# A change to a kernel

A Trainium2 kernel in Tile. Each change is traced through the code before it is run; then its result is given, and at the end why.

## The inputs

From the reference program:

~~~python
D_MODEL = 1024
BATCH = 1
SEQ = 512
DEPTH = 1
SSM_GROUP_CH = 16
SSM_WIDTH = D_MODEL // 2
SSM_GROUPS = SSM_WIDTH // SSM_GROUP_CH
SSM_STATE = 64
DT_MIN = 1e-3
DT_MAX = 1e-1
GMLP_WIDTH = D_MODEL // 2
GMLP_HEADS = 8
GMLP_HEAD_DIM = GMLP_WIDTH // GMLP_HEADS
CHUNK = 128
PROJ_WIDTH = SSM_WIDTH + 2 * GMLP_WIDTH + 2 * D_MODEL
N_EXPERTS = 32
TOP_K = 4
D_EXPERT = D_MODEL
SWIGLU_LIMIT = 7.0
SWIGLU_ALPHA = 1.702
ROUTE_BLOCK = 128
N_MOD = 6
EPS = 1e-6
kernel_name = 'hybrid_s5_gmlp_moe_block'
_first_inputs = setup_inputs
_narrow_inputs = setup_inputs
~~~

The reference program's inputs, by name, type and shape:

~~~text
x: float32 [1, 512, 1024]
c: float32 [1, 1024]
ada_w: float32 [1, 1024, 6144]
ada_b: float32 [1, 6144]
norm1_g: float32 [1, 1024]
w_in: float32 [1, 1024, 3584]
ssm_a_re: float32 [1, 32, 64]
ssm_a_im: float32 [1, 32, 64]
ssm_log_dt: float32 [1, 32]
ssm_b_re: float32 [1, 32, 64, 16]
ssm_b_im: float32 [1, 32, 64, 16]
ssm_c_re: float32 [1, 32, 16, 64]
ssm_c_im: float32 [1, 32, 16, 64]
ssm_d: float32 [1, 512]
ssm_glu_w: float32 [1, 512, 512]
ssm_glu_b: float32 [1, 512]
w_branch_a: float32 [1, 512, 1024]
gmlp_ln_g: float32 [1, 512]
gmlp_ln_b: float32 [1, 512]
gmlp_ws: float32 [1, 8, 128, 128]
gmlp_bs: float32 [1, 8, 128]
w_branch_b: float32 [1, 512, 1024]
w_out: float32 [1, 1024, 1024]
norm2_g: float32 [1, 1024]
router_w: float32 [1, 1024, 32]
router_b: float32 [1, 32]
moe_w_in: float32 [1, 32, 1024, 2048]
moe_b_in: float32 [1, 32, 2048]
moe_w_out: float32 [1, 32, 1024, 1024]
moe_b_out: float32 [1, 32, 1024]
final_g: float32 [1024]
~~~

## The kernel

This version passes the check below. Parts that the changes do not touch are left out, as marked.

~~~python
import math
from contextlib import ExitStack, nullcontext
import concourse.bass as bass
import concourse.tile as tile
from concourse import mybir
from concourse.bass import ds
from concourse._compat import with_exitstack
F32 = mybir.dt.float32
F32R = mybir.dt.float32r
BF16 = mybir.dt.bfloat16
I32 = mybir.dt.int32
U32 = mybir.dt.uint32
AF = mybir.ActivationFunctionType
OP = mybir.AluOpType
MAGIC = 12582912.0
TWO_PI_A = 6.28125
TWO_PI_B = 0.0019350051879882812
TWO_PI_C = 2.0 * math.pi - TWO_PI_A - TWO_PI_B
INV_TWO_PI = 1.0 / (2.0 * math.pi)
LN2_A = 0.693359375
LN2_B = math.log(2.0) - LN2_A
EPS = 1e-6
RSQRT_MAGIC = 1597463007.0
S, D = 512, 1024
NE, TOPK, DE = 32, 4, 1024
SLOT = 32
LAST = 384
NBMAX = S // SLOT
LIMIT, ALPHA = 7.0, 1.702
def dap(src, offset, dims):
    return bass.AP(tensor=src.tensor, offset=src.offset + offset, ap=dims)
@with_exitstack
def tile_hybrid_block(ctx: ExitStack, tc: tile.TileContext, x, c, ada_w, ada_b, norm1_g, w_in,
                      ssm_a_re, ssm_a_im, ssm_log_dt, ssm_b_re, ssm_b_im, ssm_c_re, ssm_c_im,
                      ssm_d, ssm_glu_w, ssm_glu_b, w_branch_a, gmlp_ln_g, gmlp_ln_b, gmlp_ws,
                      gmlp_bs, w_branch_b, w_out, norm2_g, router_w, router_b, moe_w_in,
                      moe_b_in, moe_w_out, moe_b_out, final_g, out, dbg=None, upto=99, nh=20, n_exp=NE, pf=(8, 8, 8, 10, 12)):
    nc = tc.nc
    v, sc, pe, gp = nc.vector, nc.scalar, nc.tensor, nc.gpsimd
    PS = bass.MemoryType.PSUM
    const = ctx.enter_context(tc.tile_pool(name="const", bufs=1))
    big = ctx.enter_context(tc.tile_pool(name="big", bufs=nh))
    dram = ctx.enter_context(tc.tile_pool(name="dram", bufs=1, space=bass.MemoryType.DRAM))
    front = ExitStack()
    sm = front.enter_context(tc.tile_pool(name="sm", bufs=1))
    sst = ExitStack()
    ssm = sst.enter_context(tc.tile_pool(name="ssm", bufs=1, side="right"))
    wst = ExitStack()
    wsp = wst.enter_context(tc.tile_pool(name="wsp", bufs=3))
    psg = front.enter_context(tc.tile_pool(name="psg", bufs=4, space=PS))
    psm = front.enter_context(tc.tile_pool(name="psm", bufs=4, space=PS))
    def H(shape, dt=F32, name="h"):
        return big.tile(shape, dt, tag="H", name=name)
    def G():
        return psg.tile([128, 512], F32, tag="g", name="g")
    def M():
        return psm.tile([128, 512], F32, tag="m", name="m")
    def dump(name, ap):
        if dbg is not None and name in dbg:
            gp.dma_start(dbg[name], ap)
    jp = sm.tile([128, 128], I32, name="jp")
    gp.iota(jp, pattern=[[1, 128]], base=0, channel_multiplier=-1)
    ident = const.tile([128, 128], F32, name="ident")
    v.tensor_scalar(ident, jp, 0.0, None, op0=OP.is_equal)
    halfpi = const.tile([128, 1], F32, name="halfpi")
    v.memset(halfpi, math.pi / 2)
    iota_c = sm.tile([128, 128], F32, name="iota_c")
    gp.iota(iota_c, pattern=[[1, 128]], base=0, channel_multiplier=0,
            allow_small_or_imprecise_dtypes=True)
    ET = mybir.EngineType
    ordered = tc.manual_schedule(engines={ET.PE, ET.DVE, ET.Activation, ET.Pool})
    ordered.__enter__()
    sy = nc.sync
    rt, sml = ssm.tile([128, 128], F32, name="rt"), ssm.tile([128, 34], F32, name="sml")
    rows, cR = sm.tile([64, 128], F32, name="rows"), sm.tile([8, 128], F32, name="cR")
# ... lines 76 to 86 left out
    def quarter_rows(src, offset):
        t = wsp.tile([128, 256], F32, tag="rb", bufs=3, name="rb")
        gp.dma_start(t, dap(src, offset, [[256, 4], [0, 32], [1, 256]]))
        return t
    def ada_load(vec):
        t = []
        for kk in range(4):
            w = H([128, 2, 1024], name="adaw")
            sy.dma_start(w, dap(ada_w, 2 * kk * 128 * 6144 + vec * 1024,
                                [[6144, 128], [128 * 6144, 2], [1, 1024]]))
            t.append(w)
        return t
    def wload(src, width, k0, col):
        w = H([128, 4, 512], name="wraw")
        sy.dma_start(w, dap(src, k0 * 128 * width + col, [[width, 128], [128 * width, 4], [1, 512]]))
        return w
    def wloads(src, width, K, col):
        return [wload(src, width, k0, col) for k0 in range(0, K, 4)]
# ... lines 105 to 130 left out
    def rsqrt_steps(dst, ms, pool, n):
        t = pool.tile([128, n], F32, tag="rs_t", bufs=2, name="rs_t")
        u = pool.tile([128, n], F32, tag="rs_u", bufs=2, name="rs_u")
        yield v.tensor_scalar(t, ms, EPS, None, op0=OP.add)
        yield v.tensor_scalar(dst.bitcast(I32), t.bitcast(I32), -0.5, RSQRT_MAGIC, op0=OP.mult, op1=OP.add)
        for _ in range(3):
            yield v.tensor_mul(u, dst, dst)
            yield v.tensor_mul(u, u, t)
            yield v.tensor_scalar(u, u, -0.5, 1.5, op0=OP.mult, op1=OP.add)
            yield v.tensor_mul(dst, dst, u)
    def rsqrt_of(dst, ms, pool, n):
        for _ in rsqrt_steps(dst, ms, pool, n):
            pass
    def split(dst_hi, dst_lo, src, lo=v):
        sc.activation(dst_hi, src, AF.Copy)
        lo.tensor_sub(dst_lo, src, dst_hi)
    later = []
    class Later:
        def __init__(self, engine):
            self.engine = engine
        def __getattr__(self, op):
            return lambda *a, **k: later.append(lambda: getattr(self.engine, op)(*a, **k))
    lv, ls = Later(v), Later(sc)
    def later_run(n):
        for f in later[:n]:
            f()
        del later[:n]
    def tt(shape, name):
        return ssm.tile([128] + list(shape), F32, name=name)
# ... lines 160 to 165 left out
    cT = sm.tile([128, 8], F32, name="cT")
    sc.activation(cT, cps[:, 0:8], AF.Silu)
    vecs = sm.tile([128, 36], F32, name="vecs")
    b0_c, b1_c, g1_c = vecs[:, 0:8], vecs[:, 8:16], vecs[:, 16:24]
    glu_bc, bs_c = vecs[:, 24:28], vecs[:, 28:36]
    are, aim = cols[:, 0:16], cols[:, 16:32]
# ... lines 172 to 186 left out
    ki = ssm.tile([128, 16], I32, name="ki")
# ... lines 188 to 193 left out
    def reduce_angle(dst, src, kt):
        lv.tensor_scalar(kt, src, INV_TWO_PI, MAGIC, op0=OP.mult, op1=OP.add)
        lv.tensor_scalar(kt, kt, MAGIC, None, op0=OP.subtract)
        lv.scalar_tensor_tensor(dst, kt, -TWO_PI_A, src, op0=OP.mult, op1=OP.add)
        lv.scalar_tensor_tensor(dst, kt, -TWO_PI_B, dst, op0=OP.mult, op1=OP.add)
        lv.scalar_tensor_tensor(dst, kt, -TWO_PI_C, dst, op0=OP.mult, op1=OP.add)
        lv.tensor_scalar(dst, dst, -math.pi, math.pi, op0=OP.max, op1=OP.min)
# ... lines 201 to 217 left out
    LB = tt([2, 4, 16], "LB")
    LC = tt([2, 4, 16], "LC")
# ... lines 220 to 223 left out
    def cmul(dr, di, ar, ai, br, bi, p, q):
        lv.tensor_mul(p, ar, br)
        lv.tensor_mul(q, ai, bi)
        lv.tensor_sub(dr, p, q)
        lv.tensor_mul(p, ar, bi)
        lv.tensor_mul(q, ai, br)
        lv.tensor_add(di, p, q)
# ... lines 231 to 253 left out
    CB = tt([2, 4, 16], "CB")
# ... lines 255 to 268 left out
    ssq8, ssq = sm.tile([128, 2, 4], F32, name="ssq8"), sm.tile([128, 4], F32, name="ssq")
# ... lines 270 to 274 left out
    cTr = sm.tile([128, 8, 32], F32, name="cTr")
# ... lines 276 to 278 left out
    rstd1 = sm.tile([128, 4], F32, name="rstd1")
# ... lines 280 to 288 left out
    def ada_vec(vec, w):
        ps = M()
        for k in range(8):
            for q in range(4):
                pe.matmul(ps[32 * q:32 * q + 32, 0:256], cTr[:, k, :],
                          w[k // 2][:, k % 2, 256 * q:256 * q + 256], start=(k == 0), stop=(k == 7))
        return ps
    def to_cols(row, name):
        ps = M()
        for j in range(2):
            pe.transpose(ps[:, 128 * j:128 * j + 128], row[:, 128 * j:128 * j + 128], ident)
        col = sm.tile([128, 8], F32, name=name)
        v.tensor_copy(col.rearrange("p (q j) -> p q j", j=2),
                      ps[:, 0:256].rearrange("p (j q r) -> p q j r", j=2, q=4)[:, :, :, 0])
        return col
    splits, split_done = [], [0]
    def product(acts, channel_major, evac, raws, lo=gp):
        P = dict(acts=acts, cm=channel_major, evac=evac, ws={}, base=len(splits), n=len(acts) // 2)
        for kp in range(P["n"]):
            splits.append((P, kp, raws[kp // 2][:, 2 * (kp % 2):2 * (kp % 2) + 2, :], lo))
        return P
    def split_to(n):
        for P, kp, raw, lo in splits[split_done[0]:n]:
            whi = wsp.tile([128, 2, 512], F32R, tag="whi", name="whi")
            wlo = wsp.tile([128, 2, 512], F32R, tag="wlo", name="wlo")
            split(whi, wlo, raw, lo)
            P["ws"][kp] = (whi, wlo)
        split_done[0] = max(split_done[0], min(n, len(splits)))
# ... lines 317 to 330 left out
    def step(P, kp, ahead=2, bank=G):
        if kp == 0:
            P["ps"] = [bank() for _ in range(4)]
        split_to(P["base"] + kp + 1 + ahead)
        for m in range(4):
            block(P, kp, m)
    def steps(P, ahead=2, bank=G):
        for kp in range(P["n"]):
            step(P, kp, ahead, bank)
    def expand(dre, dim, coef, xre, xim, tmp, k0, neg):
        def cc(i):
            return coef[:, i, :, k0:k0 + 4].rearrange("p t k -> p k t").unsqueeze(3).to_broadcast([128, 4, 4, 16])
        def xx(a_):
            return a_[:, k0:k0 + 4].unsqueeze(2).to_broadcast([128, 4, 4, 16])
# ... lines 345 to 352 left out
        else:
            v.tensor_add(im, im, p)
        for d, s_ in ((dre, re), (dim, im)):
            for g in range(2):
                dv = d.rearrange("p k (t g h) -> p k t g h", t=4, g=2)
                sc.activation(dv[64 * g:64 * g + 64, :, :, g, :], s_[64 * g:64 * g + 64], AF.Copy)
    def operators_b(qd):
        expand(Be[qd][0], Be[qd][1], CB, bre, bim, ex[qd][:, 1], 4 * qd, False)
    def transposed_b(qd):
        for a_ in range(2):
            ps = M()
            for j in range(4):
                pe.transpose(ps[:, 128 * j:128 * j + 128], Be[qd][a_][:, j], ident)
            sc.activation(BT[a_][:, 4 * qd:4 * qd + 4].rearrange("p a b -> p (a b)"), ps, AF.Copy)
    def t2(shape=(128, 512), name="t2"):
        return wsp.tile(list(shape), F32, tag="t2", bufs=2, name=name)
# ... lines 369 to 371 left out
    us = dram.tile([512, 4, 128], F32, name="us")
    zs = dram.tile([128, 16, 128], F32, name="zs")
    uT = []
    def evac_u(m, ps):
        if m == 0:
            uT.append(H([128, 4, 4, 128], name="uT"))
        sc.activation(uT[0][:, m], ps.rearrange("p (c t) -> p t c", t=4), AF.Copy)
        if m % 2:
            nc.scalar.dma_start(us[128 * m - 128:128 * m + 128].rearrange("(m p) t c -> p m t c", p=128),
                                uT[0][:, m - 1:m + 1])
# ... lines 382 to 385 left out
    a1, sh1 = sm.tile([128, 8], F32, name="a1"), sm.tile([128, 8], F32, name="sh1")
# ... lines 387 to 406 left out
    def h_in(k):
        hps[k] = ps = M()
        for i in range(4):
            pe.transpose(ps[:, 128 * i:128 * i + 128], xt[i // 2][:, i % 2, 128 * k:128 * k + 128], ident)
    def h_low():
        if low[0]:
            v.tensor_sub(*low[0])
        low[0] = None
    def h_out(k):
        h32 = t2(name="h32")
        v.tensor_scalar(h32, hps[k], a1[:, k:k + 1], sh1[:, k:k + 1], op0=OP.mult, op1=OP.add)
        sc.activation(hT[k][0], h32, AF.Copy)
        h_low()
        low[0] = (hT[k][1], h32, hT[k][0])
# ... lines 421 to 452 left out
    BT = [H([128, 16, 128], name="BT") for _ in range(2)]
# ... lines 454 to 489 left out
    CC = [H([128, 16, 128], name="CC") for _ in range(2)]
    IM = H([128, 16, 4, 32], name="IM")
# ... lines 492 to 524 left out
    U = H([128, 16, 128], name="U")
    for t in range(4):
        sy.dma_start(U[32 * t:32 * t + 32], dap(us, 128 * t, [[512, 32], [32 * 512, 16], [1, 128]]))
    pidx = ssm.tile([128, 4], F32, name="pidx")
    pi = sm.tile([128, 2], I32, name="pi")
# ... lines 530 to 554 left out
    def scan_in(qd):
# ... lines 556 to 575 left out
        ss = wsp.tile([128, 2, 4, 129], F32, tag="ss", bufs=1, name="ss")
# ... lines 577 to 588 left out
    def scan_out(qd):
        k0, ss = 4 * qd, state[qd]
        ps = M()
        for j in range(4):
            o = ps[:, 128 * j:128 * j + 128]
            pe.matmul(o, IM[:, k0 + j].rearrange("p a b -> p (a b)"), U[:, k0 + j], start=True, stop=False)
            pe.matmul(o, CC[0][:, k0 + j], ss[:, 0, j, 0:128], start=False, stop=False)
            pe.matmul(o, CC[1][:, k0 + j], ss[:, 1, j, 0:128], start=False, stop=True)
        zq = U[:, k0:k0 + 4]
        sc.activation(zq.rearrange("p a b -> p (a b)"), ps, AF.Gelu_apprx_tanh)
        nc.scalar.dma_start(zs[:, k0:k0 + 4], zq)
    sig = {}
    def gate(g, half, raws, lo=gp):
        sig[g, half] = t = H([128, 4, 512], name="sig")
        return product(hT, True, lambda m, ps, t=t: sc.activation(t[:, m], ps, AF.Sigmoid), raws, lo)
# ... lines 604 to 625 left out
    rows4 = dram.tile([4, 1024], F32, name="rows4")
    def ada_row(vec, r, w, col=None):
        rb_ = quarter_rows(ada_b, 1024 * vec)
        ps = ada_vec(vec, w)
        rv = t2(name="rv")[:, 0:256]
        if vec == 4:
            g2_ = quarter_rows(norm2_g, 0)
            v.scalar_tensor_tensor(rv, ps[:, 0:256], 1.0, rb_, op0=OP.add, op1=OP.add)
            v.tensor_mul(rv, rv, g2_)
        else:
            v.tensor_add(rv, ps[:, 0:256], rb_)
        gp.dma_start(dap(rows4, 1024 * r, [[256, 4], [1, 256]]), rv[0:128:32, :])
        return to_cols(rv, col) if col else None
# ... lines 639 to 646 left out
    bst, mv = sm.tile([128, 4, 6], F32, name="bst"), sm.tile([128, 4, 2], F32, name="mv")
# ... lines 648 to 651 left out
    rstdv = sm.tile([128, 4], F32, name="rstdv")
# ... lines 653 to 692 left out
    def branch_b(half):
        t = sig[1, half]
        return product(umT, True, lambda m, ps: v.tensor_mul(t[:, m], ps, t[:, m]), raw_b[half])
# ... lines 696 to 707 left out
    def evac_glu(m, ps):
        t = t2(name="gs")
        sc.activation(t, ps, AF.Sigmoid, bias=glu_bc[:, m:m + 1])
        v.tensor_mul(zt[:, m], t, zt[:, m])
        sc.activation(ahi[:, m], zt[:, m], AF.Copy)
        if low[0]:
            v.tensor_sub(*low[0])
        low[0] = (alo[:, m], zt[:, m], ahi[:, m])
        if m == 3:
            v.tensor_sub(*low[0])
            low[0] = None
# ... lines 719 to 746 left out
    mc = ctx.enter_context(tc.tile_pool(name="mc", bufs=1, side="right", reuse_waits="tile"))
# ... lines 748 to 758 left out
    qsel = mc.tile([128, 3, 128], F32, bufs=1, name="qsel")
    esel = mc.tile([128, 16], F32, bufs=1, name="esel")
# ... lines 761 to 768 left out
    v.tensor_copy(sf, si)
    v.tensor_scalar(qsel[:, 0], sf[:, 0], sf[:, 3, 0:1], None, op0=OP.is_equal)
    v.tensor_scalar(qsel[:, 1], sf[:, 1], sf[:, 3, 0:1], None, op0=OP.is_equal)
    v.tensor_scalar(sf[:, 1], sf[:, 1], 1.0, None, op0=OP.add)
    v.tensor_scalar(qsel[:, 2], sf[:, 1], sf[:, 3, 0:1], None, op0=OP.is_equal)
    v.tensor_scalar(esel, sf[:, 2, 0:16], sf[:, 3, 1:2], None, op0=OP.is_equal)
    steps(pglu)
    steps(pb[1], 2, M)
    acc = dram.tile([S + 64, 1024], F32, name="acc")
    hrow = dram.tile([S, 1024], F32, name="hrow")
# ... lines 779 to 806 left out
    def scale_columns(half):
        for t in raw_o[half]:
            gp.tensor_mul(t, t, g1[:, 512 * half:512 * half + 512].unsqueeze(1).to_broadcast([128, 4, 512]))
# ... lines 810 to 822 left out
    W = {}
    def weight_loads():
        for e in range(n_exp):
            W[e] = ([], [])
            for k in range(8):
# ... lines 828 to 838 left out
    def prefetch(upto_):
        while loaded[0] < upto_ and next(loads, 1) is None:
            loaded[0] += 1
    gate2q = mc.tile([128, 256], F32, bufs=1, name="gate2q")
    gate2h = mc.tile([128, 512], F32, bufs=1, name="gate2h")
# ... lines 844 to 852 left out
    tri = sm.tile([128, 128], BF16, name="tri")
    v.tensor_scalar(tri, jp, 0.0, None, op0=OP.is_gt)
    ones = sm.tile([128, 128], BF16, name="ones")
    v.memset(ones, 1.0)
    pidf = sm.tile([128, 3], F32, name="pidf")
    pii = sm.tile([128, 2], I32, name="pii")
# ... lines 859 to 863 left out
    offs = mc.tile([128, 4], F32, name="offs")
    v.tensor_scalar(offs[:, 0:1], pq, -4.0, None, op0=OP.add)
    v.tensor_sub(offs[:, 1:2], ptok, pq)
    v.tensor_scalar(offs[:, 1:2], offs[:, 1:2], float(4 * S + 4), None, op0=OP.add)
    v.tensor_scalar(offs[:, 2:3], pj2, -2.0, None, op0=OP.add)
    v.tensor_sub(offs[:, 3:4], ptok, pj2)
    v.tensor_scalar(offs[:, 3:4], offs[:, 3:4], float(2 * S + 2), None, op0=OP.add)
    rep64 = sm.tile([128, 128], F32, name="rep64")
    gp.iota(iota_r, pattern=[[0, 2], [1, 64]], base=0, channel_multiplier=0,
            allow_small_or_imprecise_dtypes=True)
    v.tensor_scalar(rep64, iota_r, ptok, None, op0=OP.is_equal)
    gp.iota(iota_r, pattern=[[0, 4], [1, 32]], base=0, channel_multiplier=0,
            allow_small_or_imprecise_dtypes=True)
    for j in range(4):
        v.tensor_scalar(rep32[j], iota_r, 32.0 * j, ptok, op0=OP.add, op1=OP.is_equal)
    one_col = sm.tile([128, 1], F32, name="one_col")
    v.memset(one_col, 1.0)
    tok4 = sm.tile([128, 4], F32, name="tok4")
    for i in range(4):
        v.tensor_scalar(tok4[:, i:i + 1], ptok, float(128 * i + 1), None, op0=OP.add)
    hx = wsp.tile([128, 2, 4, 129], F32, tag="ss", bufs=1, name="hx").rearrange("p a b c -> p (a b c)")
    ssq2, rstd2 = sm.tile([128, 2, 4], F32, name="ssq2"), sm.tile([128, 4], F32, name="rstd2")
    lg = sm.tile([128, 4, 32], F32, name="lg")
    lps = {}
    m8, i8 = sm.tile([128, 4, 8], F32, name="m8"), sm.tile([128, 4, 8], U32, name="i8")
    wts, wsum, negm = [sm.tile([128, 4, n], F32, name=m) for n, m in ((4, "wts"), (1, "wsum"), (1, "negm"))]
    mk = hx[:, 512:768].bitcast(BF16).rearrange("p (i k e) -> p i k e", i=4, k=4)
    pos = mc.tile([128, 16], F32, name="pos")
    i32 = iota_c[:, 0:32].unsqueeze(1).to_broadcast([128, 4, 32])
    sc.activation(wsum[:, 0], iota_c[:, 0:1], AF.Exp)
    iota_l = iota_r
    gp.tensor_copy(iota_l, iota_c)
    def transposes(i, j):
        xx = x2[i // 2][:, i % 2, 512 * j:512 * j + 512]
        ps = M()
        for k in range(4):
            pe.transpose(ps[:, 128 * k:128 * k + 128], xx[:, 128 * k:128 * k + 128], ident)
        xT = wsp.tile([128, 512], F32, tag="t2", bufs=2, name="xT")
        sc.activation(xT, ps, AF.Copy)
        return xT
    def logits(i, j, xT):
        ps = M()
        if j:
            pe.matmul(ps[:, 0:32], ident, lg[:, i], start=True, stop=False)
        for k in range(4):
            pe.matmul(ps[:, 0:32], xT[:, 128 * k:128 * k + 128], rw[:, 4 * j + k], start=(j == k == 0), stop=(k == 3))
        if j:
            lps[i] = ps[:, 0:32]
        else:
            sc.activation(lg[:, i], ps[:, 0:32], AF.Copy)
    def after_out(half, m, ps):
        xx = x2[m // 2][:, m % 2]
        hs = slice(512 * half, 512 * half + 512)
        v.tensor_add(xx[:, hs], ps, xx[:, hs])
        sc.activation(hx[:, 0:512], xx[:, hs], AF.Square, scale=1.0 / 32.0, accum_out=ssq2[:, half, m:m + 1])
        if half:
            nc.sync.dma_start(acc[128 * m:128 * m + 128], xx)
            prefetch(pf[m + 1])
    def norm(i):
        y = rstd2[:, i:i + 1]
        t, u = [sm.tile([128, 1], F32, tag=n, bufs=2, name=n) for n in ("rs1", "rs2")]
        yield v.tensor_scalar(t, ssq2[:, 0, i:i + 1], ssq2[:, 1, i:i + 1], EPS, op0=OP.add, op1=OP.add)
        yield v.tensor_scalar(y.bitcast(I32), t.bitcast(I32), -0.5, RSQRT_MAGIC, op0=OP.mult, op1=OP.add)
        yield v.tensor_scalar(t, t, -0.5, None, op0=OP.mult)
        for _ in range(3):
            yield v.tensor_scalar(u, y, y, t, op0=OP.mult, op1=OP.mult)
            yield v.scalar_tensor_tensor(y, u, 1.5, y, op0=OP.add, op1=OP.mult)
    def choose(i):
        y, ns = rstd2[:, i:i + 1], slice(4 * i, 4 * i + 4)
        yield v.scalar_tensor_tensor(lg[:, i], lps[i], y, lbias, op0=OP.mult, op1=OP.add)
        yield v.max(m8[:, i], lg[:, i])
        yield v.max_index(i8[:, i], m8[:, i], lg[:, i])
        yield v.tensor_tensor(mk[:, i], i8[:, i, 0:4].unsqueeze(2).to_broadcast([128, 4, 32]), i32, op=OP.is_equal)
        sc.activation(negm[:, i], m8[:, i, 0:1], AF.Copy, scale=-1.0)
        sc.activation(wts[:, i], m8[:, i, 0:4], AF.Exp, bias=negm[:, i], accum_out=wsum[:, i])
        sc.activation(rv[:, ns, 0], mk[:, i], AF.Copy, scale=tok4[:, i:i + 1])
    def scaled(i):
        xx, y, h2 = x2[i // 2][:, i % 2], rstd2[:, i:i + 1], h2s[i // 2][:, i % 2]
        js = slice(0, 1024 if i < 3 else LAST)
        sc.activation(h2[:, js], xx[:, js], AF.Copy, scale=y)
        gp.tensor_mul(h2[:, js], h2[:, js], g2row[:, js])
        gp.tensor_add(h2[:, js], h2[:, js], sh2row[:, js])
        if i < 3:
            gp.dma_start(hrow[128 * i:128 * i + 128], h2)
    def last_rows():
        xx, y, h2, js = x2[1][:, 1], rstd2[:, 3:4], h2s[1][:, 1], slice(LAST, 1024)
        yield v.scalar_tensor_tensor(h2[:, js], xx[:, js], y, g2row[:, js], op0=OP.mult, op1=OP.mult)
        yield v.tensor_add(h2[:, js], h2[:, js], sh2row[:, js])
        nc.sync.dma_start(hrow[384:512], h2)
    def placed(i):
        pps = M()
        for j in range(i, -1, -1):
            for k in range(4):
                pe.matmul(pps[:, 0:32], tri if j == i else ones, mk[:, j, k], start=(j == i and k == 0),
                          stop=(j == 0 and k == 3))
        return pps
    def positions(i, pps):
        ns = slice(4 * i, 4 * i + 4)
        yield v.tensor_mul(rv[:, ns, 1], mk[:, i], pps[:, 0:32].unsqueeze(1).to_broadcast([128, 4, 32]))
        yield v.reduce_sum(pos[:, ns], rv[:, ns, 1], axis=mybir.AxisListType.X)
        yield v.tensor_tensor(oh[:, ns, 0:64], iota_l[:, 0:64].unsqueeze(1).to_broadcast([128, 4, 64]),
                              pos[:, ns].unsqueeze(2).to_broadcast([128, 4, 64]), op=OP.is_equal)
        yield v.reciprocal(wsum[:, i], wsum[:, i])
        yield v.tensor_scalar(wts[:, i], wts[:, i], wsum[:, i], None, op0=OP.mult)
        yield v.tensor_mul(rv[:, ns, 1], mk[:, i], wts[:, i].unsqueeze(2).to_broadcast([128, 4, 32]))
    def one_hots(first, n, i):
        for k in range(4 * i, 4 * i + 4):
            v.tensor_scalar(oh[:, k, 0:n], iota_l[:, 0:n], float(first), pos[:, k:k + 1], op0=OP.add, op1=OP.is_equal)
    def spread(t, n, i):
        for k in range(4 * i, 4 * i + 4):
            pe.matmul(t[0:n, 0:64], oh[:, k, 0:n], rv[:, k].rearrange("p a e -> p (a e)"),
                      start=(k == 0), stop=(k == 15))
    def in_turn(*gens):
        gens = list(gens)
        while gens:
            gens = [g for g in gens if next(g, in_turn) is not in_turn]
    step(po[0], 2)
    step(po[0], 3)
    h2s = [H([128, 2, 1024], name="h2") for _ in range(2)]
    prefetch(pf[0])
    xT = {}
    po[1]["ps"] = [G() for _ in range(4)]
    for kp, m in [(0, m) for m in range(4)] + [(kp, m) for m in range(4) for kp in range(1, 4)]:
        split_to(len(splits) - 3 + (m if kp == 0 else 3))
        block(po[1], kp, m)
        if kp == 0:
            xT[m, 0] = transposes(m, 0)
            if m:
                logits(m - 1, 0, xT[m - 1, 0])
        elif kp == 1:
            if m == 0:
                logits(3, 0, xT[3, 0])
            else:
                xT[m - 1, 1] = transposes(m - 1, 1)
                scaled(m - 1)
        elif kp == 2 and m:
            logits(m - 1, 1, xT[m - 1, 1])
        elif kp == 3 and m < 3:
            in_turn(*([choose(m - 1)] if m else []), norm(m), *([positions(m - 2, placed(m - 2))] if m > 1 else []))
    xT[3, 1] = transposes(3, 1)
    slot_ps = psg.tile([128, 512], F32, tag="g", name="slot_ps")
    spread(slot_ps, 64, 0)
    pps = placed(1)
    in_turn(choose(2), norm(3))
    scaled(3)
    logits(3, 1, xT[3, 1])
    in_turn(choose(3), positions(1, pps))
    in_turn(positions(2, placed(2)), last_rows())
    spread(slot_ps, 64, 1)
    pps = placed(3)
    spread(slot_ps, 64, 2)
    in_turn(positions(3, pps))
    spread(slot_ps, 64, 3)
    wst.close()
    rt = ctx.enter_context(tc.tile_pool(name="rt", bufs=1, side="right", reuse_waits="tile"))
    tab0 = rt.tile([128, 1, 32, 3], I32, name="tab0")
    tab1 = rt.tile([128, 4, 32, 3], I32, name="tab1")
    tabl = dram.tile([18, 128, 96], I32, name="tabl")
    nbt = rt.tile([1, 33], I32, name="nbt")
    nbf = sm.tile([1, 33], F32, name="nbf")
    cps = M()
    for j in range(4):
        for k in range(4):
            pe.matmul(cps[:, 0:32], ones, mk[:, j, k], start=(j == k == 0), stop=(j == k == 3))
    v.tensor_scalar(nbf[:, 0:32], cps[0:1, 0:32], 1.0 / SLOT, (SLOT - 1) / (2.0 * SLOT), op0=OP.mult, op1=OP.add)
    v.tensor_scalar(nbf[:, 0:32], nbf[:, 0:32], MAGIC, MAGIC, op0=OP.add, op1=OP.subtract)
    v.reduce_max(nbf[:, 32:33], nbf[:, 0:32], axis=mybir.AxisListType.X)
    v.tensor_copy(nbt, nbf)
    def tables(t, n, reps, tab, mul, o, ps_, tile_):
        N = len(reps)
        r = tile_("slt")[0:n]
        sc.activation(r, t[0:n, 0:64], AF.Copy)
        ps = ps_()
        for b, rep in enumerate(reps):
            pe.matmul(ps[:, 64 * b:64 * b + 64], rep[0:n], r, start=True, stop=True)
        pv = ps[:, 0:64 * N].rearrange("p (n v e) -> p n v e", n=N, v=2)
        iv, em = [tile_(n).rearrange("p (n e) -> p n e", e=32)[:, 0:N] for n in ("iv", "em")]
        v.tensor_scalar(em, pv[:, :, 0], 0.0, None, op0=OP.is_equal)
        v.tensor_scalar(iv, pv[:, :, 0], mul, offs[:, o:o + 1], op0=OP.mult, op1=OP.add)
        v.scalar_tensor_tensor(tab[:, :, :, 0], em, 8192.0, iv, op0=OP.mult, op1=OP.add)
        v.scalar_tensor_tensor(tab[:, :, :, 1], em, offs[:, o + 1:o + 2], iv, op0=OP.mult, op1=OP.add)
        sc.activation(tab[:, :, :, 2].bitcast(F32), pv[:, :, 1], AF.Copy)
    def front_tile(n):
        return sm.tile([128, 64], F32, name=n)
    tables(slot_ps, 64, [rep64], tab0, 2.0, 2, M, front_tile)
    ordered.__exit__(None, None, None)
    xab = [rt.tile([128, 512], F32, name=f"xab{a}") for a in range(3)]
    xcd = [[rt.tile([128, 256], F32, name=f"xcd{a}{b}") for b in range(3)] for a in range(3)]
    for t in xab + xcd[0] + xcd[1] + xcd[2]:
        gp.memset(t, 0.0)
    if upto < 3:
        front.close()
        return
    front.close()
    mo = ctx.enter_context(tc.tile_pool(name="mo", bufs=2, reuse_waits="tile"))
    pab = ctx.enter_context(tc.tile_pool(name="pab", bufs=1, space=PS, reuse_waits="tile"))
    pcd = ctx.enter_context(tc.tile_pool(name="pcd", bufs=3, space=PS, reuse_waits="tile"))
    pst = ctx.enter_context(tc.tile_pool(name="pst", bufs=2, space=PS, reuse_waits="tile"))
    def mo_tile(n):
        if n == "slt":
            return mo.tile([128, 512], F32, tag="xab", bufs=2, name=n)[:, 0:64]
        return mo.tile([128, 256], F32, tag={"iv": "g", "em": "u"}[n], bufs=1, name=n)[:, 0:128]
    def PT():
        return pst.tile([128, 512], F32, tag="pt", name="pt")
    def gather(dst, rows_, idx, n):
        gp.indirect_dma_start(out=dst, out_offset=None, in_=rows_,
                              in_offset=bass.IndirectOffsetOnAxis(ap=idx, axis=0),
                              bounds_check=n * S - 1, oob_is_err=False)
    nbs = {}
    def gather_all(e, b=0, end=3):
        if b == 0:
            nbs[e] = nc.values_load(nbt[0:1, e:e + 1], min_val=0, max_val=NBMAX)
            gather(xab[e % 3], hrow2, tab0[:, 0, e, 0:1], 2)
        else:
            gather(xcd[e % 3][b - 1], hrow4, rows_of(e)[b - 1][:, 0:1], 4)
        if b < end:
            with tc.If(nbs[e] > b + 2):
                gather_all(e, b + 1, end)
    def rows_of(e):
        return [tab1[:, b, e] for b in range(3)]
    def transposed(src, n, tag, bufs):
        ps = PT()
        for j in range(n):
            pe.transpose(ps[:, 128 * j:128 * j + 128], src[:, 128 * j:128 * j + 128], ident)
        t = mo.tile([128, 128 * n], F32, tag=tag, bufs=bufs, name=tag)
        sc.activation(t, ps[:, 0:128 * n], AF.Copy)
        return t.rearrange("p (a b) -> p a b", a=n)
    def swiglu(p, act_tag, act_bufs):
        g, u, sg = [mo.tile([128, 256], F32, tag=t, bufs=1, name=t) for t in ("g", "u", "s")]
        act = mo.tile([128, 256], F32, tag=act_tag, bufs=act_bufs, name="act")
        v.tensor_scalar(g, p[:, 0:256], LIMIT, None, op0=OP.min)
        sc.activation(sg, g, AF.Sigmoid, scale=ALPHA)
        v.tensor_scalar(u, p[:, 256:512], -LIMIT, LIMIT, op0=OP.max, op1=OP.min)
        v.tensor_mul(g, g, sg)
        v.scalar_tensor_tensor(act, u, 1.0, g, op0=OP.add, op1=OP.mult)
        return act
    def biased(o, s_, n, cols_, first=True):
        return pe.matmul(o, s_, bhl[:, n, cols_], start=first, stop=False)
    def ab_up(xT, wi, sel, n):
        p = [pab.tile([128, 512], F32, tag=f"pu{u}", name="pu") for u in range(2)]
        for u in range(2):
            biased(p[u], sel[:, 1 + u], n, slice(0, 512))
        for k, u in [(k, u) for k in range(4) for u in range(2)] + [(k, u) for u in range(2) for k in range(4, 8)]:
            for g in range(2):
                pe.matmul(p[u][64 * g:64 * g + 64, :].rearrange("p (a b) -> p a b", a=2),
                          xT[:, k % 4, 64 * (k // 4):64 * (k // 4) + 64],
                          wi[k][:, :, 512 * g + 256 * u:512 * g + 256 * u + 256], start=False, stop=(k == 7))
        return p
    def ab_down(p, aT, j, wo, ks):
        for k in ks:
            for g in range(2):
                pe.matmul(p[64 * g:64 * g + 64, :], aT[:, k % 2, 16 * (k - k % 4):16 * (k - k % 4) + 64],
                          wo[k // 2 + j][:, k % 2, 512 * g:512 * g + 512], start=False, stop=(j == 1 and k == 5))
    def PC():
        return pcd.tile([128, 512], F32, tag="pc", name="pc")
    def c_up(xT, wi, sel, n, out=("actc", 3)):
        p = PC()
        biased(p, sel[:, 0], n, slice(0, 512))
        for k in range(8):
            for g in range(4):
                pe.matmul(p[32 * g:32 * g + 32, :].rearrange("p (a b) -> p a b", a=2),
                          xT[:, k % 2, 32 * (k // 2):32 * (k // 2) + 32], wi[k][:, :, 256 * g:256 * g + 256],
                          start=False, stop=(k == 7))
        return swiglu(p, *out)
    def c_down(aT, wo, sel, n, row):
        p = PC()
        biased(p[:, 0:256], sel[:, 0], n, slice(512, 768))
        for k in range(8):
            for g in range(4):
                pe.matmul(p[32 * g:32 * g + 32, 0:256], aT[:, k % 2, 32 * (k // 2):32 * (k // 2) + 32],
                          wo[k // 2][:, k % 2, 256 * g:256 * g + 256], start=False, stop=(k == 7))
        y = mo.tile([128, 256], F32, tag="yc", bufs=2, name="yc")
        v.scalar_tensor_tensor(y, p[:, 0:256], row[:, 2:3].bitcast(F32), gate2q, op0=OP.mult, op1=OP.mult)
        give(y, acc4, row[:, 1:2])
    def give(y, rows_, icol):
        gp.indirect_dma_start(out=rows_, out_offset=bass.IndirectOffsetOnAxis(ap=icol, axis=0),
                              in_=y, in_offset=None, compute_op=OP.add)
    def late_cols(e, ib):
        t = mo.tile([128, 3], I32, tag="lc", bufs=1, name="lc")
        gp.dma_start(t, tabl[ds(ib, 1), :, 3 * e:3 * e + 3].rearrange("o p w -> (o p) w"))
        return t
    late = dram.tile([NBMAX, 128, 256], F32, name="late")
    def of(ib):
        return late[ds(ib, 1)].rearrange("o p d -> (o p) d")
    gather_all(0, end=0)
    def later_tables(ch):
        t = PT()
        for i in range(4):
            one_hots(128 * ch - 64, 128, i)
            spread(t, 128, i)
        tab = mo.tile([128, 512], F32, tag="yab", bufs=1, name="tl")[:, 0:384].bitcast(I32) if ch > 1 else None
        tab = tab.rearrange("p (n e w) -> p n e w", n=4, w=3) if ch > 1 else tab1
        tables(t, 128, rep32, tab, 4.0, 0, PT, mo_tile)
        gp.dma_start(tabl[4 * ch - 2:4 * ch + 2].rearrange("n p f -> p n f"), tab.rearrange("p n e w -> p n (e w)"))
    later_tables(1)
    with tc.If(nc.values_load(nbt[0:1, 32:33], min_val=0, max_val=NBMAX) > 6):
        for ch in (2, 3, 4):
            later_tables(ch)
    with tc.If(nbs[0] > 2):
        gather_all(0, 1, 2)
    with tc.If(nbs[0] > 4):
        gather_all(0, 3)
    gather_all(1)
    first = dram.tile([1, 96], I32, name="first")
    nc.sync.dma_start(first, tab0[0:1].rearrange("p a e w -> p (a e w)"))
    prefetch(24)
    def expert(e, xT, sel):
        (wi, wo), n, nb = W[e], e // 16, nbs[e]
        x_, rows_ = xcd[e % 3], rows_of(e)
        if e + 2 < n_exp:
            gather_all(e + 2)
        act = [None] * 3
        def x_of(b):
            return transposed(x_[b], 2, "xc", 2)
        def up(b):
            act[b] = c_up(x_of(b), wi, sel, n)
        def down(b):
            c_down(transposed(act[b], 2, "ac", 2), wo, sel, n, rows_[b])
        def up_late():
            with tc.For_i(5, nb, 1) as ib:
                gather(x_[2], hrow4, late_cols(e, ib)[:, 0:1], 4)
                gp.dma_start(of(ib), c_up(x_of(2), wi, sel, n, ("yc", 2)))
        def down_late():
            with tc.For_i(5, nb, 1) as ib:
                al = mo.tile([128, 256], F32, tag="yc", bufs=2, name="al")
                gp.dma_start(al, of(ib))
                c_down(transposed(al, 2, "ac", 2), wo, sel, n, late_cols(e, ib))
        def more(f, late_f, b=0):
            with tc.If(nb > b + 2):
                if b < 3:
                    f(b)
                    more(f, late_f, b + 1)
                else:
                    late_f()
        more(up, up_late)
        p = ab_up(xT, wi, sel, n)
        ab = [swiglu(t, "act", 2) for t in p]
        nxt = start(e + 1) if e + 1 < n_exp else None
        aT0 = transposed(ab[0], 2, "aab", 2)
        more(down, down_late)
        pd = pab.tile([128, 512], F32, tag="pd", name="pd")
        for u in range(2):
            biased(pd[:, 256 * u:256 * u + 256], sel[:, 1 + u], n, slice(512, 768), u == 0)
        ab_down(pd, aT0, 0, wo, (0, 1))
        aT1 = transposed(ab[1], 2, "aab", 2)
        ab_down(pd, aT0, 0, wo, (4, 5))
        ab_down(pd, aT1, 1, wo, (0, 1, 4, 5))
        yo = mo.tile([128, 512], F32, tag="yab", bufs=1, name="yab")
        v.scalar_tensor_tensor(yo, pd, tab0[:, 0, e, 2:3].bitcast(F32), gate2h, op0=OP.mult, op1=OP.mult)
        give(yo, acc2, tab0[:, 0, e, 1:2])
        if e + 2 < n_exp:
            prefetch(12 * (e + 3))
        return nxt
    def start(e):
        xT = transposed(xab[e % 3], 4, "xab", 2)
        sel = mo.tile([128, 3, 128], F32R, tag="sel", bufs=2, name="sel")
        v.tensor_scalar(sel, qsel, esel[:, e % 16:e % 16 + 1], None, op0=OP.mult)
        return xT, sel
    with tc.manual_schedule(engines={mybir.EngineType.PE}):
        s_ = start(0)
        for e in range(n_exp):
            s_ = expert(e, *s_)
    fg = H([128, 1024], name="fg")
    nc.sync.dma_start(fg, dap(final_g, 0, [[0, 128], [1, 1024]]))
    fs, fr = mo.tile([128, 4], F32, bufs=1, name="fs"), mo.tile([128, 4], F32, bufs=1, name="fr")
    for i in range(4):
        t = H([128, 2, 1024], name="fin")
        nc.sync.dma_start(t[:, 0], acc[128 * i:128 * i + 128])
        sc.activation(t[:, 1], t[:, 0], AF.Square, scale=1.0 / 32.0, accum_out=fs[:, i:i + 1])
        rsqrt_of(fr[:, i:i + 1], fs[:, i:i + 1], mo, 1)
        v.scalar_tensor_tensor(t[:, 1], t[:, 0], fr[:, i:i + 1], fg, op0=OP.mult, op1=OP.mult)
        nc.sync.dma_start(dap(out, i * 128 * 1024, [[1024, 128], [1, 1024]]), t[:, 1])
_INS = ['x', 'c', 'ada_w', 'ada_b', 'norm1_g', 'w_in', 'ssm_a_re', 'ssm_a_im', 'ssm_log_dt',
        'ssm_b_re', 'ssm_b_im', 'ssm_c_re', 'ssm_c_im', 'ssm_d', 'ssm_glu_w', 'ssm_glu_b',
        'w_branch_a', 'gmlp_ln_g', 'gmlp_ln_b', 'gmlp_ws', 'gmlp_bs', 'w_branch_b', 'w_out',
        'norm2_g', 'router_w', 'router_b', 'moe_w_in', 'moe_b_in', 'moe_w_out', 'moe_b_out',
        'final_g']
def kernel(**inputs):
    import numpy as np
    import concourse.bacc as bacc
    from concourse.bass_utils import run_bass_kernel_spmd
    nc = bacc.Bacc("TRN2", target_bir_lowering=False, num_devices=1)
    arrays, args = {}, []
    for name in _INS:
        a = np.ascontiguousarray(inputs[name])
        arrays[f"in_{name}"] = a
        args.append(nc.dram_tensor(f"in_{name}", a.shape, mybir.dt.from_np(a.dtype),
                                   kind="ExternalInput").ap())
    args.append(nc.dram_tensor("out", (1, S, D), F32, kind="ExternalOutput").ap())
    with tile.TileContext(nc) as tc:
        tile_hybrid_block(tc, *args)
    r = run_bass_kernel_spmd(nc, [arrays], core_ids=[0])
    return r.results[0]["out"]
~~~

## The check

Each version is built for the chip and then run in the instruction-level simulator with its race detector on. The run must end, and the outputs must be finite and agree with the reference within bounds. A version can fail by a data race, a semaphore race, a deadlock, NaN or inf, wrong values, a read of memory that it has not written, or a refusal by the build. The simulator fills memory that was never written with NaN and refuses most reads of bytes that still belong to an earlier tile. Tile gives a tile its slot at its first write; tiles of one tag take their slots in the order in which the code first writes them, while other ready work may be reordered; a deadlock over slots is found when the kernel is built. The race detector takes semaphore waits and drains, with what follows from them, as order. Queue order serves between TensorE's matmuls and transposes, except in the row-tile case below; on another engine it does not order a compute instruction's write after an earlier compute instruction's read, whatever the distance. It also counts as data races, when nothing orders them, two engines on one PSUM bank and 32-partition quadrant, reads included; two matmuls from different row tiles of one tiling mode into one bank and quadrant; and two Pool instructions in which different Q7 cores both read or both write the same 16 partitions, the cores being counted from each operand's start partition. A wait on an engine's compute instruction covers its earlier compute instructions. Most reads of SBUF or PSUM bytes last written under another tensor's name are refused, padding included.

## Change 1, to the kernel above

~~~diff
--- before.py
+++ after.py
@@ -1061,7 +1061,7 @@
     pst = ctx.enter_context(tc.tile_pool(name="pst", bufs=2, space=PS, reuse_waits="tile"))
     def mo_tile(n):
         if n == "slt":
-            return mo.tile([128, 512], F32, tag="xab", bufs=2, name=n)[:, 0:64]
+            return mo.tile([128, 256], F32, tag="yc", bufs=2, name=n)[:, 0:64]
         return mo.tile([128, 256], F32, tag={"iv": "g", "em": "u"}[n], bufs=1, name=n)[:, 0:128]
     def PT():
         return pst.tile([128, 512], F32, tag="pt", name="pt")
@@ -1146,6 +1146,11 @@
     def of(ib):
         return late[ds(ib, 1)].rearrange("o p d -> (o p) d")
     gather_all(0, end=0)
+    def start(e):
+        xT = transposed(xab[e % 3], 4, "xab", 2)
+        sel = mo.tile([128, 3, 128], F32R, tag="sel", bufs=2, name="sel")
+        v.tensor_scalar(sel, qsel, esel[:, e % 16:e % 16 + 1], None, op0=OP.mult)
+        return xT, sel
     def later_tables(ch):
         t = PT()
         for i in range(4):
@@ -1156,6 +1161,9 @@
         tables(t, 128, rep32, tab, 4.0, 0, PT, mo_tile)
         gp.dma_start(tabl[4 * ch - 2:4 * ch + 2].rearrange("n p f -> p n f"), tab.rearrange("p n e w -> p n (e w)"))
     later_tables(1)
+    ordered = tc.manual_schedule(engines={ET.PE})
+    ordered.__enter__()
+    s_ = start(0)
     with tc.If(nc.values_load(nbt[0:1, 32:33], min_val=0, max_val=NBMAX) > 6):
         for ch in (2, 3, 4):
             later_tables(ch)
@@ -1214,15 +1222,9 @@
         if e + 2 < n_exp:
             prefetch(12 * (e + 3))
         return nxt
-    def start(e):
-        xT = transposed(xab[e % 3], 4, "xab", 2)
-        sel = mo.tile([128, 3, 128], F32R, tag="sel", bufs=2, name="sel")
-        v.tensor_scalar(sel, qsel, esel[:, e % 16:e % 16 + 1], None, op0=OP.mult)
-        return xT, sel
-    with tc.manual_schedule(engines={mybir.EngineType.PE}):
-        s_ = start(0)
-        for e in range(n_exp):
-            s_ = expert(e, *s_)
+    for e in range(n_exp):
+        s_ = expert(e, *s_)
+    ordered.__exit__(None, None, None)
     fg = H([128, 1024], name="fg")
     nc.sync.dma_start(fg, dap(final_g, 0, [[0, 128], [1, 1024]]))
     fs, fr = mo.tile([128, 4], F32, bufs=1, name="fs"), mo.tile([128, 4], F32, bufs=1, name="fr")
~~~

### Trace

1. Hunks in order.
   - `mo_tile("slt")`: tag `xab` [128,512] becomes tag `yc` [128,256]; `bufs=2` and the 64-column view stay.
   - `start` is defined before `later_tables`, with its body unchanged: a `pt` bank, an `xab` slot and a `sel` slot.
   - After `later_tables(1)`: a PE manual schedule is entered and `s_ = start(0)` is issued, ahead of the `> 6` block.
   - The old `start`, the `with` and its `start(0)` go. The expert loop is dedented, and the schedule is left after it.

2. Names. `ET = mybir.EngineType` is set near the top of the same function. The earlier `ordered` was exited after `tables(slot_ps, ...)`, so rebinding loses nothing and nests nothing. `start` uses `transposed`, `qsel`, `esel` and `xab`, all bound above the new call; `expert` still finds `start` as a closure. There is no name error.

3. Does `yc` hold the table tile, and do all users agree on its size? `yc` users are `c_up(..., ("yc", 2))` through `swiglu`, `y` in `c_down`, and `al`: each [128,256] F32, 1024 B a partition, bufs 2. The new tile is the same. `xab` keeps [128,512] and bufs 2 from `transposed(xab[e % 3], 4, "xab", 2)`. The pool total does not move.

4. Slots of `yc` by hand. `later_tables(1)` takes slot 0; in the block ch 2, 3, 4 take 1, 0, 1. Each is written by `sc.activation(r, t[0:n, 0:64], AF.Copy)` with n = 128 and read only by the four `rep[0:n]` matmuls just after, so it is free before its slot comes round. No `yc` tile of an expert is live then. The matmul reads columns 0:64, exactly those written; later `act`, `y` and `al` write all 256 columns before reading. No stale bytes remain in view.

5. Why the tag moved: xT now lives across the block. Slots of `xab`: `start(0)` takes 0, `start(1)` inside expert 0 takes 1, `start(2)` takes 0 after expert 0's `ab_up` has read xT. Had `slt` stayed on `xab`, three tiles would have rotated past a live one. With `yc` nothing in the block asks for `xab`. `sel` likewise: 0, 1, 0, and nobody else uses that tag.

6. Are the inputs of the early `start(0)` there? `gather_all(0, end=0)` writes `xab[0]` and precedes it. Its rows come from `hrow`, its indices from `tab0`; both are produced earlier. The gather has 128 indices, and `gp.memset(t, 0.0)` filled the tile before. The transposes read 4 × 128 columns, all written. `qsel` and `esel` were written under those names long before. The next gather into `xab[0]` is `gather_all(3)` in expert 1, a tracked write after read. This closes on Tile's dependency tracking.

7. PSUM `pt`, two banks. `later_tables(1)`: t bank 0, ps bank 1. `start(0)` takes bank 0 once the activation has copied t into r. In the block, ch 2's t takes bank 1 after the vector reads and the ScalarE copy of pv; ps takes bank 0 after xT's copy. ch 3 and 4 repeat it. In every tile all readers come before the next request but one, so could a circular wait form? PE order is spread, rep matmuls, `start(0)`'s transposes, spread, and each waits only on earlier work; none appears.

8. The manual PE schedule now covers the `> 6` block and the `nbs[0]` blocks. In code order PE does the transposes, then per ch 16 spread matmuls and 4 rep matmuls. `one_hots` for i = 1 overwrites `oh[:, 4:8]`, which the preceding chunk's matmuls read; the vector writes wait on those. PE never needs anything issued after it. The expert region already held conditional blocks inside this schedule, with `nxt = start(e + 1)` live across `more(down, down_late)`, the same form as xT across the new block.

9. Does removing the old position drop a wait? Between old and new places stand `gather_all(0, 1, 2)`, `gather_all(0, 3)`, `gather_all(1)`, the `first` copy and `prefetch(24)`. They write xcd, `xab[1]`, `first` and H tiles, none of which `start(0)` reads. The H-slot requests keep their code order; `weight_loads` is partly left out, but `start(0)` takes no H slot.

10. Matmul operands: transposes are full 128-row; `sel` stays F32R from a vector write. No operand changes memory or partition span, and arithmetic is unchanged.

11. Weighing: no fault found. The riskiest new access is xT and `sel` held across the `> 6` block; it closes on `tag="yc"` in `mo_tile`, which leaves `xab` to xT alone. The remaining doubt is the builder's handling of the longer manual region. A pass is forecast.

Verdict before the run: it passes the check (chance of passing: 88 in 100).

### Result

The version passed the check.

## Why change 1 passed

A near version deadlocked:

~~~text
DeadlockException: Deadlock detected!
Tile sel_4536 (needed by I-4537, InstTensorScalarPtr from kernel.py::1152) is waiting for a slot of tag 'sel' (without tag= or offset=, a tile's tag is its name) of pool 'mo' (bufs=2); all of that tag's slots are held by sel_3441, sel_3976.
Tile slt_3492 (needed by I-3457, BassTileConditionalBlock from kernel.py::1167) is waiting for a slot of tag 'xab' of pool 'mo' (bufs=2); only 1 of that tag's slots is held (by xab_3439), but this control-flow block can't start until as many are free as its body uses.
[cut]
~~~

From that version to this one:

~~~diff
--- before.py
+++ after.py
@@ -1062,5 +1062,5 @@
     def mo_tile(n):
         if n == "slt":
-            return mo.tile([128, 512], F32, tag="xab", bufs=2, name=n)[:, 0:64]
+            return mo.tile([128, 256], F32, tag="yc", bufs=2, name=n)[:, 0:64]
         return mo.tile([128, 256], F32, tag={"iv": "g", "em": "u"}[n], bufs=1, name=n)[:, 0:128]
     def PT():
~~~

The change moves `s_ = start(0)` ahead of the `> 6` block, so its xT (tag `xab`) and its `sel` stay live across that block. xT is freed only by expert 0's `ab_up`, whose matmuls follow the block in the manual PE order. The block therefore must not need the slot that xT holds.

The line that ensures this is `return mo.tile([128, 256], F32, tag="yc", bufs=2, name=n)[:, 0:64]`. The block's `slt` tiles then ask for `yc`. The earlier `later_tables(1)` releases its `yc` tile after its `rep[0:n]` matmuls, which precede the block, and no expert tile on that tag comes before it.

The near version differs in that line alone, with `slt` on `xab`. Its message says `slt_3492` of the conditional block waits while one slot is held by `xab_3439`, and that a block cannot start until as many slots are free as its body uses. With `bufs=2` and three `slt` tiles in the body, that number is likely two. `xab_3439` is likely xT of `start(0)`: its reader waits behind the block, and the block waits for its slot. The `sel_4536` line is likely downstream: `sel_3441` and `sel_3976` would be the tiles of the first two `start` calls, stuck behind the same block.

On a chip. No chip run of this version is shown, and a pass in the simulator leaves that open.

The trace in hindsight. The forecast was right. Step 5 decided it: xT lives across the block, and the move to `yc` leaves `xab` to xT. Its "three tiles would have rotated past a live one" names the right slot conflict. It lacks the builder's rule, printed in the message, that the block waits for all the slots its body uses before it starts.

Steps 4, 7 and 8 recount correctly: `yc` slots 0, then 1, 0, 1; two `pt` banks; 16 spread and 4 rep matmuls per chunk. Step 9's list of what lies between the two places omits the `> 6` block itself; steps 5, 7 and 8 cover it. The pass settles the doubt left in step 11 about the longer manual region.

To carry over. When a tile is made live across a conditional block in Tile and its reader follows that block in a manual engine order, list the tags whose tiles the block's body first writes: the block starts only when as many slots of each such tag are free as its body needs, so if the live tile's tag is among them it must leave that many.
